# A change to a kernel

A Trainium2 kernel in Tile. Each change is traced through the code before it is run; then its result is given, and at the end why.

## The inputs

From the reference program:

~~~python
D_MODEL = 1024
BATCH = 1
SEQ = 512
DEPTH = 1
GRID_W = 64
CTX_LEN = 256
N_ADA = 9
FFN_HIDDEN = 2816
D_HYENA = 512
HYENA_N_PROJ = 3
SHORT_CONV_W = 3
FILTER_EMB_BANDS = 16
FILTER_EMB_DIM = 1 + 2 * FILTER_EMB_BANDS
FILTER_HIDDEN = 64
FILTER_INNER = 2
FILTER_OUT_SCALE = 0.02 * FILTER_HIDDEN ** -0.5
DECAY_TARGET = 1e-2
FAST_DECAY_PCT = 0.3
SLOW_DECAY_PCT = 1.5
N_DIFF_HEADS = 4
DIFF_HEAD_DIM = 64
D_DIFF = N_DIFF_HEADS * 2 * DIFF_HEAD_DIM
D_MIX = D_HYENA + D_DIFF
D_IN = HYENA_N_PROJ * D_HYENA + 3 * D_DIFF
ROPE_BASE = 10000.0
Q_BLOCK = 128
RMS_EPS = 1e-6
SUBLN_EPS = 1e-5
kernel_name = 'hybrid_hyena_diffattn_dit_layer'
_drawn_inputs = setup_inputs
def setup_inputs(seed: int = 0) -> dict:
    key = jax.random.key(seed)
    ks = jax.random.split(key, 24)
    def nrm(k, shape, s):
        return s * jax.random.normal(k, shape, jnp.float32)
    return {
        'x': nrm(ks[0], (BATCH, SEQ, D_MODEL), 1.0),
        'c': nrm(ks[1], (BATCH, D_MODEL), 1.0),
        'ctx': nrm(ks[2], (BATCH, CTX_LEN, D_MODEL), 1.0),
        'c_ctx': nrm(ks[3], (D_MODEL,), 1.0),
        'ada_w': nrm(ks[4], (DEPTH, D_MODEL, N_ADA * D_MODEL), 0.5 * D_MODEL ** -0.5),
        'ada_b': nrm(ks[5], (DEPTH, N_ADA * D_MODEL), 0.01),
        'norm_g': 1.0 + nrm(ks[6], (DEPTH, 3, D_MODEL), 0.02),
        'ffn_w_gate': nrm(ks[7], (DEPTH, 2, D_MODEL, FFN_HIDDEN), D_MODEL ** -0.5),
        'ffn_w_up': nrm(ks[8], (DEPTH, 2, D_MODEL, FFN_HIDDEN), D_MODEL ** -0.5),
        'ffn_w_down': nrm(ks[9], (DEPTH, 2, FFN_HIDDEN, D_MODEL), FFN_HIDDEN ** -0.5),
        'w_in': nrm(ks[10], (DEPTH, D_MODEL, D_IN), D_MODEL ** -0.5),
        'w_out': nrm(ks[11], (DEPTH, D_MIX, D_MODEL), D_MIX ** -0.5),
        'hyena_conv_w': nrm(ks[12], (DEPTH, SHORT_CONV_W, HYENA_N_PROJ * D_HYENA), SHORT_CONV_W ** -0.5),
        'hyena_conv_b': nrm(ks[13], (DEPTH, HYENA_N_PROJ * D_HYENA), 0.01),
        'filt_w1': nrm(ks[14], (DEPTH, FILTER_EMB_DIM, FILTER_HIDDEN), FILTER_EMB_DIM ** -0.5),
        'filt_b1': nrm(ks[15], (DEPTH, FILTER_HIDDEN), 0.1),
        'filt_w_inner': nrm(ks[16], (DEPTH, FILTER_INNER, FILTER_HIDDEN, FILTER_HIDDEN), FILTER_HIDDEN ** -0.5),
        'filt_b_inner': nrm(ks[17], (DEPTH, FILTER_INNER, FILTER_HIDDEN), 0.1),
        'filt_sin_freq': 1.0 + nrm(ks[18], (DEPTH, FILTER_HIDDEN), 0.02),
        'filt_w_out': nrm(ks[19], (DEPTH, FILTER_HIDDEN, 2 * D_HYENA), FILTER_OUT_SCALE),
        'hyena_bias': nrm(ks[20], (DEPTH, D_HYENA), 1.0),
        'diff_lambda': nrm(ks[21], (DEPTH, 4, DIFF_HEAD_DIM), 0.1),
        'diff_subln_g': 1.0 + nrm(ks[22], (DEPTH, 2 * DIFF_HEAD_DIM), 0.02),
        'final_g': 1.0 + nrm(ks[23], (D_MODEL,), 0.02),
    }
def setup_inputs(seed=0):
    import zlib
    import numpy as np
    out = dict(_drawn_inputs(seed))
    spreads = {}
    factors = {'ada_b': 3.94,
     'norm_g': 5.761,
     'hyena_conv_b': 8.0,
     'filt_w1': 2.822,
     'filt_b1': 8.0,
     'filt_b_inner': 8.0,
     'filt_sin_freq': 8.0,
     'filt_w_out': 2.951,
     'diff_subln_g': 64.0,
     'final_g': 8.087,
     'diff_lambda': 8.0}
    for name, (base, spread) in spreads.items():
        noise = np.random.default_rng([zlib.crc32(name.encode()), seed]).standard_normal(out[name].shape)
        drawn = base * np.exp(spread * noise) if base else spread * noise
        out[name] = __import__('jax').numpy.asarray(drawn.astype(out[name].dtype))
    for name, factor in factors.items():
        out[name] = (out[name] * factor).astype(out[name].dtype)
    return out
~~~

## The kernel

This version passes the check below. Parts that the changes do not touch are left out, as marked.

~~~python
import math
import numpy as np
import concourse.bass as bass
import concourse.tile as tile
from concourse import mybir
from concourse.masks import make_identity
from concourse._compat import with_exitstack
from contextlib import ExitStack
F32 = mybir.dt.float32
F32R = mybir.dt.float32r
AF = mybir.ActivationFunctionType
ALU = mybir.AluOpType
AX = mybir.AxisListType
PSUM = bass.MemoryType.PSUM
P = 128
D = 1024
KT = D // P
TL = 512
TC = 256
TT = TL + TC
FF = 2816
# ... lines 22 to 28 stand in the diff
DH = 512
HC = 256
NL = 512
HEADS = 4
EPS = 1e-6
SUB_EPS = 1e-5
LAM_INIT = 0.8 - 0.6 * math.exp(0.0)
ARENA_R, ARENA_R2, ARENA_F = 28672, 8192, 18496
GAP = 64
R2_AT = ARENA_R + GAP
# ... lines 39 to 47 left out
Gv Z G G Z G Z Z Z G Z Z Z G Cg I0 Dg I0 I1 T0 T0 I1 S0 Cg Dgv T0 C S0 C Cg C X0 S0 T1 T1 S1g X0 S0 T1 Y0 Q0
# ... lines 49 to 64 left out
class Arena:
# ... lines 66 to 70 left out
    def extend(self, ap, at, words):
        self.parts.append((at, at + words, ap))
        self.free = sorted(self.free + [(at, at + words, 0)])
    def view(self, a, b):
# ... lines 75 to 77 left out
        raise MemoryError("block across parts")
    def get(self, words, at=None):
        words = (words + 7) // 8 * 8
        small = words < SMALL and self.zone > 0
        best = None
        segs = self.free
        runs = []
        for s, e, t in segs:
            if runs and runs[-1][-1][1] == s:
                runs[-1].append((s, e, t))
            else:
                runs.append([(s, e, t)])
        for run in runs:
            lo, hi = run[0][0], run[-1][1]
            if hi - lo < words:
                continue
            for start in (lo, hi - words):
                t = max(tt for s, e, tt in run if s < start + words and e > start)
                inside = start >= self.words - self.zone and self.zone > 0
                key = (small != inside, hi - lo != words, t)
                if best is None or key < best[0]:
                    best = (key, start)
        if at is not None:
            cover = sum(max(0, min(e, at + words) - max(s, at)) for s, e, _ in segs)
            best = (None, at) if cover == words else None
        if best is None:
            raise MemoryError(f"arena: no {words} words in {segs}")
        a, b = best[1], best[1] + words
        rest = []
        for s, e, t in segs:
            if e <= a or s >= b:
                rest.append((s, e, t))
                continue
            if s < a:
                rest.append((s, a, t))
            if e > b:
                rest.append((b, e, t))
        self.free = sorted(rest)
        self.low = min(self.low, sum(e - s for s, e, _ in self.free))
        return Block(self, a, b)
    def put(self, *blocks):
        for b in blocks:
            ar = b.arena
            ar.clock += 1
            ar.free = sorted(ar.free + [(b.a, b.b, ar.clock)])
# ... lines 123 to 125 left out
    def v(self, *dims):
        n = math.prod(dims)
        assert n <= self.b - self.a
        ap = self.arena.view(self.a, self.a + n)
        if len(dims) == 1:
            return ap
        names = "abcde"[:len(dims)]
        kw = {x: d for x, d in zip(names[1:], dims[1:])}
        return ap.rearrange(f"p ({' '.join(names)}) -> p {' '.join(names)}", **kw)
class Ring:
    def __init__(self, arena, n, words):
        self.blocks = [arena.get(words) for _ in range(n)]
        self.i = 0
    def next(self):
        self.i += 1
        return self.blocks[(self.i - 1) % len(self.blocks)]
@with_exitstack
def dit_layer(ctx: ExitStack, tc: tile.TileContext, a, out):
    nc = tc.nc
# ... lines 145 to 155 stand in the diff
        s = PC[name][0] + i
        return prm[:, s:s + n]
    ident = const.tile([P, P], F32, name="ident")
    make_identity(nc, ident)
    ones_d = const.tile([P, P], F32, name="ones_d")
    V.memset(ones_d, 1.0 / D)
    ones_e = const.tile([P, P], F32, name="ones_e")
    V.memset(ones_e, 1.0 / P)
    eps_t = const.tile([P, 2], F32, name="eps_t")
    V.memset(eps_t[:, 0:1], EPS)
# ... lines 166 to 173 left out
    A = Arena(const.tile([P, ARENA_F], F32, name="arena_f"), ARENA_F, ZONE_F)
    R = Arena(const.tile([P, ARENA_R], F32R, name="arena_r"), ARENA_R)
    sL_b, sC_b = A.get(KT * TL), A.get(KT * TC)
    sL, sC = sL_b.v(KT, TL), sC_b.v(KT, TC)
    def s_seg(seg):
        t0, n, st = seg
        return sL[:, :, t0:t0 + n] if st == 0 else sC[:, :, t0 - TL:t0 - TL + n]
    r_raw, r_h, r_l = Ring(A, 2, 2048), Ring(R, 3, 1024), Ring(R, 3, 1024)
    aux = {"lo": V, "ew": G}
    def take(parts, word):
        name = word.rstrip("gvp")
        aux["plain"] = "p" in word[len(name):]
        aux["lo"], aux["ew"] = G if "g" in word[len(name):] else V, V if "v" in word[len(name):] else G
        next(parts[name])
        aux["lo"], aux["ew"] = V, G
    def split(hi, lo, src, eng=V):
        S.copy(hi, src)
        eng.tensor_tensor(out=lo, in0=src, in1=hi.bitcast(F32), op=ALU.subtract)
    def stream(src, width=1024):
        raw = r_raw.next()
        nc.sync.dma_start(raw.v(2 * width), src)
        res = []
        for c in range(2):
            h, l = r_h.next().v(width), r_l.next().v(width)
            split(h, l, raw.v(2, width)[:, c, :], aux["lo"])
            res.append((h, l))
        return res
    def mm3(out_, lh, ll, rh, rl, start, stop):
        T.matmul(out_, lh, rh, start=start, stop=False)
        T.matmul(out_, lh, rl, start=False, stop=False)
        T.matmul(out_, ll, rh, start=False, stop=stop)
    def finish_mods(j, st, src):
        s0 = PC["ada_b"][0] + 8 * j
        V.tensor_tensor(out=mod[:, st, j, :], in0=src, in1=prm[:, s0:s0 + 8], op=ALU.add)
        if j % 3 == 1:
            n = j // 3
            V.scalar_tensor_tensor(out=gsc[:, st, n, :], in0=mod[:, st, j, :], scalar=1.0,
                                   in1=pc("g", 8 * n, 8), op0=ALU.add, op1=ALU.mult)
        if j in (2, 8):
            V.tensor_scalar(out=hg[:, st, j // 8, :], in0=mod[:, st, j, :], scalar1=0.5, scalar2=None, op0=ALU.mult)
    def first_mods(ring, slots, rows):
        banks = []
        def products():
            for i in range(KT):
                t = bank1(f"ada_a{i}")
                banks.append(t)
                for c in range(2):
                    h, l = slots[c]
                    w = ring.next().v(1024)
# ... lines 223 to 226 left out
                    else:
                        split(h, l, w, aux["lo"])
                    for k in range(4):
                        for vec, x in terms:
                            T.matmul(t[0:4, 0:256], vec[:, 4 * c + k, :], x[:, 256 * k:256 * k + 256],
                                     start=c + k == 0 and x is terms[0][1], stop=c + k == 4 and x is terms[-1][1])
                    yield
        def places():
            for i in range(KT):
                t = banks[i]
                row, red_b = rows.next().v(256)[0:4], A.get(8)
                red = red_b.v(2, 4)[:, :, 0:2]
                S.copy(row, t[0:4, 0:256])
                for j in range(2):
                    T.transpose(t[:, 256 + 4 * j:260 + 4 * j], row[:, P * j:P * j + P], ident[0:4, 0:4])
                V.tensor_reduce(out=red, in_=t[:, 256:264].rearrange("p (j h s) -> p j s h", j=2, h=2),
                                axis=AX.X, op=ALU.add)
                for j in range(2):
                    V.tensor_scalar(out=mod[:, :, j, i], in0=red[:, j, :], scalar1=pc("ada_b", 8 * j + i),
                                    scalar2=None, op0=ALU.add)
                V.tensor_scalar(out=gsc[:, :, 0, i], in0=mod[:, :, 1, i], scalar1=1.0, scalar2=pc("g", i),
                                op0=ALU.add, op1=ALU.mult)
                A.put(red_b)
                yield
        return products(), places()
# ... lines 252 to 263 stand in the diff
        ring = Ring(A, 2, D)
        for j in js:
            streams = (0, 1) if j < 5 else (0,)
            acc_b = [A.get(D) for _ in streams]
            for k in range(KT):
                w = ring.next().v(D)
                nc.sync.dma_start(w, a["ada"][j - 2, :, k, :])
                for st in streams:
                    acc, sc = acc_b[st].v(D), cs[:, k, st:st + 1]
                    if k == 0:
# ... lines 274 to 284 stand in the diff
        r, t = rb.v(n), tb.v(n)
        e = eps_t[:, eps_col:eps_col + 1]
        S.activation(r, mean_ps, AF.Abs_reciprocal_sqrt, bias=e)
        V.scalar_tensor_tensor(out=t, in0=mean_ps, scalar=e, in1=r, op0=ALU.add, op1=ALU.mult)
        V.scalar_tensor_tensor(out=t, in0=t, scalar=-0.5, in1=r, op0=ALU.mult, op1=ALU.mult)
        V.scalar_tensor_tensor(out=r, in0=t, scalar=1.5, in1=r, op0=ALU.add, op1=ALU.mult)
        tmp.put(tb)
        return rb
    def rms_sum(seg, n_add=KT, tmp=A, eng=V):
        s, n = s_seg(seg), seg[1]
        acc_b, sq = tmp.get(n), [tmp.get(n) for _ in range(2)]
        S.activation(acc_b.v(n), s[:, 0, :], AF.Square)
        for k in range(1, KT):
            S.activation(sq[k % 2].v(n), s[:, k, :], AF.Square)
            if k < n_add:
                eng.tensor_tensor(out=acc_b.v(n), in0=acc_b.v(n), in1=sq[k % 2].v(n), op=ALU.add)
        return [acc_b] + (sq if n_add == KT else [sq[(KT - 1) % 2], sq[KT % 2]]), n_add
    def rms_rinv(seg, name, blocks, n_add, tmp=A):
        n = seg[1]
        m = bank1(f"ms_{name}")[:, :n]
        left = KT - n_add
        for i, b in enumerate(blocks[:1 + left]):
            T.matmul(m, ones_d, b.v(n), start=i == 0, stop=i == left)
        A.put(*blocks)
        return rinv_of(m, 0, n, tmp)
    def modulate(seg, nidx, uh, ul, k, y, rb):
        t0, n, st = seg
        sc, sh = gsc[:, st, nidx, k:k + 1], mod[:, st, 3 * nidx, k:k + 1]
        hi, lo = uh[:, k, t0:t0 + n], ul[:, k, t0:t0 + n]
        V.scalar_tensor_tensor(out=y, in0=s_seg(seg)[:, k, :], scalar=sc, in1=rb.v(n), op0=ALU.mult, op1=ALU.mult)
        S.activation(hi, y, AF.Identity, bias=sh)
        if aux["lo"] is V:
            V.scalar_tensor_tensor(out=lo, in0=y, scalar=sh, in1=hi.bitcast(F32), op0=ALU.add, op1=ALU.subtract)
        else:
            G.tensor_scalar(out=y, in0=y, scalar1=1.0, scalar2=sh, op0=ALU.mult, op1=ALU.add)
            G.tensor_tensor(out=lo, in0=y, in1=hi.bitcast(F32), op=ALU.subtract)
    def adaln(seg, nidx, u, name):
        n = seg[1]
        sums = rms_sum(seg)
        yield
        rb = rms_rinv(seg, name, *sums)
        yield
        ys = Ring(A, 3, n)
        for k in range(KT):
            y = ys.next().v(n)
            modulate(seg, nidx, *u(), k, y, rb)
            if k == KT - 1:
                A.put(rb, *ys.blocks)
# ... lines 333 to 350 left out
    def combine(t, lo, hi):
        eb = A.get(2 * HC)
        e = eb.v(2 * HC)
        S.copy(e, t[0])
        V.tensor_tensor(out=lo, in0=t[1], in1=e, op=ALU.add)
        V.tensor_tensor(out=hi, in0=e, in1=t[1], op=ALU.subtract)
        A.put(eb)
    flt = {}
    def filter_mlp():
        half = NL // 2
        flt["w"], h_b, h2_b = A.get(2 * DH), A.get(NL), A.get(half)
        tmp_b = [A.get(half) for _ in range(2)] + [A.get(3 * P)]
# ... lines 363 to 368 left out
        for i in range(3):
            z = bank1(f"flt_z{i}")[:, :half]
            T.matmul(z, ws[:, i, :], h, start=True, stop=True)
# ... lines 372 to 378 left out
            if i < 2:
                S.activation(h, x, AF.Sin)
            else:
                for j in range(2):
                    S.activation(h_b.v(2, half)[:64, j, :], x[64 * j:64 * j + 64], AF.Sin)
# ... lines 384 to 386 left out
    def filter_spectrum():
        m_b = [[R.get(1024, A_AT + 4096 + (2 * i + j) * 1024) for j in range(2)] for i in range(2)]
        fw = [[b.v(1024) for b in x] for x in m_b]
        raw = r_raw.blocks[1]
        nc.sync.dma_start(raw.v(2048), a["dft"][0])
        for i in range(2):
            split(fw[i][0], fw[i][1], raw.v(2, 1024)[:, i, :])
# ... lines 394 to 396 left out
        dec_r, hd_r, t_r, sp_r = Ring(A, 2, HC), Ring(A, 2, 2 * HC), Ring(A, 2, HC), Ring(A, 1, 4 * HC)
        for half in range(2):
            for lt in range(4):
                dec = dec_r.next().v(HC)
                nc.gpsimd.dma_start(dec, a["decay"][half, lt])
                hd = hd_r.next().v(2, HC)
                hp = bank1(f"flt_o{half}{lt}").rearrange("p (d c) -> p d c", d=2)
                T.matmul(hp, h[:, lt * P:(lt + 1) * P], wo[:, half], start=True, stop=True)
# ... lines 405 to 408 left out
                for i, op in enumerate((ALU.add, ALU.subtract)):
                    t = t_r.next().v(HC)
                    aux["ew"].tensor_tensor(out=t, in0=hd[:, 0, :], in1=hd[:, 1, :], op=op)
                    split(s_b[i][0].v(4, HC)[:, lt, :], s_b[i][1].v(4, HC)[:, lt, :], t)
                if half and lt == 3:
                    A.put(flt["h"], flt["w"], *dec_r.blocks, *hd_r.blocks, *t_r.blocks)
                yield
            for ft in range(2):
                t = dft_fwd(fw, lambda par, trig, m: [b.v(4, HC)[:, 2 * par + m, :] for b in s_b[trig]],
                            ft, [bank1(f"dft_k{half}{ft}{i}") for i in range(2)])
                sp_b = sp_r.next()
# ... lines 420 to 422 left out
                if half and ft:
                    A.put(*sp_r.blocks, *s_b[0], *s_b[1], *m_b[0], *m_b[1])
                yield
    def ffn(idx, n_tok, segs, tail_segs, u_b, uh, ul, places, wd_at, side, before_last, first):
        act_b = Ring(A, 2, n_tok)
        f0 = 0
        for g, nf in enumerate(GROUPS):
            last = g == len(GROUPS) - 1
            ah_b, al_b = [R.get(nf * n_tok, x) for x in places(g, nf)]
            ah, al = ah_b.v(nf, n_tok), al_b.v(nf, n_tok)
            for fi in range(nf):
                if f0 + fi < N_FIRST:
                    for _ in first:
                        pass
                    split(ah[:, fi, :], al[:, fi, :], late["act"].v(N_FIRST, n_tok)[:, fi, :])
# ... lines 438 to 441 left out
                t = bank2(f"gu{idx}{g}{fi}")
                pg, pu = t[:, 0:n_tok], t[:, 512:512 + n_tok]
                for m, pp in enumerate((pg, pu)):
                    wh, wl = [w.rearrange("p (k f) -> p k f", k=KT) for w in wgt[m]]
                    for t0, n, _ in segs:
                        for k in range(KT):
                            mm3(pp[:, t0:t0 + n], wh[:, k, :], wl[:, k, :],
                                uh[:, k, t0:t0 + n], ul[:, k, t0:t0 + n], k == 0, k == KT - 1)
                act = act_b.next().v(n_tok)
                S.activation(act, pg, AF.Silu)
                V.tensor_tensor(out=act, in0=pu, in1=act, op=ALU.mult)
                split(ah[:, fi, :], al[:, fi, :], act)
                side(f0 + fi)
            if last:
                A.put(*act_b.blocks)
            def down(i, wh, wl, d, seg):
                t0, n, st = seg
                t = bank1(f"dn{idx}{g}{i}{d}")[:, :n]
                for f in range(nf):
                    mm3(t, wh[:, f, :], wl[:, f, :], ah[:, f, t0:t0 + n], al[:, f, t0:t0 + n], f == 0, f == nf - 1)
                dst = s_seg(seg)[:, d, :]
                V.scalar_tensor_tensor(out=dst, in0=t, scalar=hg[:, st, idx, d:d + 1], in1=dst,
                                       op0=ALU.mult, op1=ALU.add)
            wsrc = [a["wd"][(f0 * P * D + dp * nf * P * 256):(f0 * P * D + (dp + 1) * nf * P * 256)]
                    .rearrange("(p x) -> p x", p=P) for dp in range(4)]
            if not last:
                for dp in range(4):
                    wgt = stream(wsrc[dp], nf * P)
                    for d2 in range(2):
                        wh, wl = [w.rearrange("p (f d) -> p f d", f=nf) for w in wgt[d2]]
                        d = 2 * dp + d2
                        for i, seg in enumerate(segs):
                            down(i, wh, wl, d, seg)
                A.put(ah_b, al_b)
            else:
                A.put(*u_b)
                wd_b = [R.get(nf * D, wd_at + i * nf * D) for i in range(2)]
                wdh, wdl = [b.v(4, 2, nf, P) for b in wd_b]
                for dp in range(4):
                    raw = r_raw.next()
                    nc.sync.dma_start(raw.v(2 * nf * P), wsrc[dp])
                    split(wdh[:, dp], wdl[:, dp], raw.v(2, nf, P))
                after = before_last()
                for i, seg in enumerate(tail_segs):
                    for d in range(KT):
                        if i and d == 0:
                            yield
                        down(i, wdh[:, d // 2, d % 2], wdl[:, d // 2, d % 2], d, seg)
# ... lines 490 to 494 left out
            f0 += nf
    def macaron1(u_b, uh, ul, pre, act_b, side, steps):
        NP0 = GROUPS1[0]
        x_b = [R.get(1024, A_AT + 12 * 2 * HT), R.get(1024, R2_AT + 6144), R.get(1024, R2_AT + 7168)]
        slots = [(b.v(2, 512)[:, 0, :], b.v(2, 512)[:, 1, :])
                 for b in x_b + r_h.blocks[::-1] + r_l.blocks[::-1]]
        NS = len(slots)
        ab = R.get(2 * 4 * TT, R2_AT)
        acts = {}
        def act_views(nf):
            return [ab.v(2, 4, TT)[:, i, 0:nf, :] for i in range(2)]
        acts[0] = act_views(NP0)
        ah, al = acts[0]
        for f in range(NP0):
            if f == 0:
                pg, pu = [t[:, :TT] for t in pre]
            else:
                wgt = stream(a["wgu0"][f])
                pg, pu = bank2(f"g0{f}")[:, :TT], bank2(f"u0{f}")[:, :TT]
                for m, pp in enumerate((pg, pu)):
                    wh, wl = [w.rearrange("p (k f) -> p k f", k=KT) for w in wgt[m]]
                    for t0, n, _ in (SEG_L, SEG_C):
# ... lines 517 to 527 stand in the diff
        b11, b12, b21, b22 = blk(0, 0), blk(0, 1), blk(1, 0), blk(1, 1)
# ... lines 529 to 561 stand in the diff
        for g, nf in enumerate(GROUPS1):
            last = g == len(GROUPS1) - 1
            if g:
                for pr in range(nf // 2):
                    for m in range(2):
                        units.append(a["wgu1"][(f0 - NP0) // 2 + pr, m])
                        order += [("p", (g, pr, m, j), len(units) - 1) for j in range(7)]
            n_d = min(KT, 2048 // (nf * P))
            for d in range(KT):
                if d % n_d == 0:
                    at = f0 * P * D + d * nf * P * P
                    units.append(a["wd1"][at:at + n_d * nf * P * P].rearrange("(p x) -> p x", p=P))
                order.append(("d", (g, nf, d, d % n_d), len(units) - 1))
            f0 += nf
        raws = {}
        def load(u):
            if u < len(units):
                raws[u] = r_raw.next()
                nc.sync.dma_start(raws[u].v(2048)[:, :units[u].shape[1]], units[u])
        s_r = [A.get(512) for _ in range(2)]
        sv = [b.v(512) for b in s_r]
        def source(i):
            kind, arg, u = order[i]
            if kind == "d":
                g, nf, d, dd = arg
                return raws[u].v(2048)[:, dd * nf * P:(dd + 1) * nf * P], []
            a11, a12, a21, a22 = [raws[u].v(4, 512)[:, k, :] for k in range(4)]
            j = arg[3]
            src = (a11, sv[1], a21, sv[0], a12, a22, sv[1])[j]
            sums = {1: [(sv[0], a21, a22, ALU.add), (sv[1], sv[0], a11, ALU.subtract)],
                    2: [(a21, a11, a21, ALU.subtract)], 6: [(sv[1], a12, sv[1], ALU.subtract)]}.get(j, [])
            return src, sums
# ... lines 594 to 597 left out
        def cast(i):
            u = order[i][2]
            if i == 0 or order[i - 1][2] != u:
                load(u + 1)
            src = source(i)[0]
            S.copy(slots[i % NS][0][:, :src.shape[1]], src)
        def low(i):
            src = source(i)[0]
            h, l = [w[:, :src.shape[1]] for w in slots[i % NS]]
            V.tensor_tensor(out=l, in0=src, in1=h.bitcast(F32), op=ALU.subtract)
# ... lines 608 to 616 stand in the diff
                terms = ((wh, bh), (wh, bl), (wl, bh))
# ... lines 618 to 668 stand in the diff
            for f in fs:
                mm3(t, wh[:, f, :], wl[:, f, :], ah[:, f, t0:t0 + n], al[:, f, t0:t0 + n], f == fs[0], f == fs[-1])
            return t
        def after_down(t, d, seg):
            dst = s_seg(seg)[:, d, :]
            V.scalar_tensor_tensor(out=dst, in0=t, scalar=hg[:, seg[2], 0, d:d + 1], in1=dst, op0=ALU.mult, op1=ALU.add)
        LA = NS - 1
        load(0)
        for i in range(LA):
# ... lines 678 to 690 stand in the diff
            if kind == "p":
# ... lines 692 to 728 stand in the diff
    SEG_L, SEG_C = (0, TL, 0), (TL, TC, 1)
    SEG_A, SEG_B = (0, TL // 2, 0), (TL // 2, TL // 2, 0)
    S.activation(cs.rearrange("p k s -> p s k"), pc("c", 0, 16).rearrange("p (s k) -> p s k", s=2), AF.Silu)
    split(cs4[:, :, 0:2], cs4[:, :, 2:4], cs)
    S.copy(cs0[:, :, 0:2], cs)
# ... lines 734 to 740 stand in the diff
        spare = r_raw.blocks[1]
        ada_ring.blocks += [Block(A, spare.a + i * 1024, spare.a + (i + 1) * 1024) for i in range(2)]
        y_r = [Ring(E, 2, TL), Ring(E, 2, TC)]
        slots = [(r_h.blocks[2].v(1024), r_l.blocks[2].v(1024)), [b.v(KT * TT)[:, KT * TT - 1024:] for b in u_b]]
        first = {}
        def load_x():
            for i in range(2):
                nc.sync.dma_start(sL[:, 4 * i:4 * i + 4, :], a["xT"][:, 4 * i:4 * i + 4, :])
                yield
            nc.sync.dma_start(sC, a["ctxT"])
            yield
        def first_norm(i):
            seg = (SEG_L, SEG_C)[i]
            sums = rms_sum(seg, tmp=E, eng=aux["ew"])
            yield
            rb = rms_rinv(seg, f"a{i}", *sums, tmp=E)
            yield
            for k in range(KT):
                y = y_r[i].next().v(seg[1])
# ... lines 760 to 764 left out
        def first_tile(i):
            t0, n, _ = (SEG_L, SEG_C)[i]
            for k in range(KT):
                for m in range(2):
                    if m not in first:
                        first[m] = bank2(f"gu0{m}")
                    wh, wl = first["w"][m]
                    mm3(first[m][:, t0:t0 + n], wh[:, k, :], wl[:, k, :], uh[:, k, t0:t0 + n], ul[:, k, t0:t0 + n],
                        k == 0, k == KT - 1)
                yield
        prods, places = first_mods(ada_ring, slots, rows)
        parts = {"x": load_x(), "A": prods, "M": places, "P": filter_mlp(), "R0": first_norm(0), "R1": first_norm(1),
                 "E": first_weights(), "f0": first_tile(0), "f1": first_tile(1), "B": spec}
        for word in START.split():
            take(parts, word)
        for name, g in parts.items():
            assert name == "B" or next(g, 0) == 0, name
    R.extend(ctx.enter_context(tc.tile_pool(name="late", bufs=1)).tile([P, ARENA_R2], F32R, name="arena_r2"),
             R2_AT, ARENA_R2)
    steps = ada_steps(ADA)
    def side(f):
        for _ in range(SIDE[f] if f < len(SIDE) else 0):
# ... lines 787 to 793 stand in the diff
    u_b = [R.get(KT * TT, U_AT + i * KT * TT) for i in range(2)]
    uh, ul = u_b[0].v(KT, TT), u_b[1].v(KT, TT)
    def proj(pp, h, l, t0, n):
        h, l = [w.rearrange("p (k f) -> p k f", k=KT) for w in (h, l)]
        for k in range(KT):
            mm3(pp, h[:, k, :], l[:, k, :], uh[:, k, t0:t0 + n], ul[:, k, t0:t0 + n], k == 0, k == KT - 1)
    yhy_d = dram.tile([4, P, TL], F32, name="yhy_d")
    def hy_tile(i, wgt, dst):
        t = bank1(f"hy_ps{i}")
        proj(t, wgt[0], wgt[1], 0, TL)
        w0 = PC["conv_w"][0]
        S.activation(dst, t, AF.Identity, scale=prm[:, w0 + 12 + i:w0 + 13 + i], bias=pc("conv_b", i))
        V.scalar_tensor_tensor(out=dst[:, 1:], in0=t[:, :TL - 1], scalar=prm[:, w0 + i:w0 + i + 1],
                               in1=dst[:, 1:], op0=ALU.mult, op1=ALU.add)
        V.scalar_tensor_tensor(out=dst[:, :TL - 1], in0=t[:, 1:], scalar=prm[:, w0 + 24 + i:w0 + 25 + i],
                               in1=dst[:, :TL - 1], op0=ALU.mult, op1=ALU.add)
    dft_b = {}
    def dft_load():
        for n, at in (("e", A_AT), ("o", A_AT + 4096), ("t", A_AT + 6144)):
            dft_b[n] = [R.get(1024, at), R.get(1024, at + 1024)]
        raw = r_raw.next()
        nc.sync.dma_start(raw.v(2048), a["dft"][0])
        for i, n in enumerate("eo"):
            split(dft_b[n][0].v(1024), dft_b[n][1].v(1024), raw.v(2, 1024)[:, i, :], aux["lo"])
        yield
        raw = r_raw.next()
        nc.sync.dma_start(raw.v(2048)[:, 0:1024], a["dft"][1][:, 0:1024])
        split(dft_b["t"][0].v(1024), dft_b["t"][1].v(1024), raw.v(2048)[:, 0:1024], aux["lo"])
        yield
    hy = {0: {}, 1: {}}
    def hy_in(half):
# ... lines 825 to 827 left out
        for c2 in range(2):
            ct = 2 * half + c2
            x_b = [A.get(TL) for _ in range(2)]
# ... lines 831 to 837 left out
    def hy_fwd(half):
# ... lines 839 to 842 left out
        for e in range(2):
            t = bank1(f"ut{half}{e}")
            for lt in range(2):
                for c2 in range(2):
                    T.transpose(t[:, lt * HC + c2 * P:lt * HC + (c2 + 1) * P],
                                uc[:, c2, e, lt * P:(lt + 1) * P], ident)
            split(ut_b[0].v(2, 2 * HC)[:, e], ut_b[1].v(2, 2 * HC)[:, e], t)
        yield
        h["t"] = []
        for ft in range(2):
            fw = [[b.v(1024) for b in dft_b[n]] for n in "eo"]
            t = bank2(f"dft_u{half}{ft}")
# ... lines 855 to 859 left out
    def hy_spec(half):
# ... lines 861 to 863 left out
        for ft in range(2):
            k_b, u_b2 = [A.get(4 * HC) for _ in range(2)]
# ... lines 866 to 872 left out
            for i in range(2):
# ... lines 874 to 876 left out
                V.tensor_tensor(out=us[:, i, 0, :], in0=tm[:, 0, 0, :], in1=tm[:, 0, 1, :], op=ALU.subtract)
# ... lines 878 to 880 left out
            V.tensor_tensor(out=gf[:, 1, :], in0=yf[:, 0, :], in1=yf[:, 1, :], op=ALU.subtract)
            split(gh[:, ft], gl[:, ft], gf, aux["lo"])
# ... lines 883 to 892 left out
    def hy_out(half):
# ... lines 894 to 897 left out
        for c2 in range(2):
# ... lines 899 to 901 left out
            t = bank1(f"y_ps{ct}").rearrange("p (e m) -> p e m", e=2)
# ... lines 903 to 925 left out
    def rotated(t, x):
# ... lines 927 to 929 left out
        S.copy(raw, t)
        V.tensor_tensor(out=x, in0=t, in1=rope[:, 0, :], op=ALU.mult)
        V.stream_shuffle(sw, raw, mask)
        aux["ew"].tensor_tensor(out=sw, in0=sw, in1=rope[:, 1, :], op=ALU.mult)
        V.tensor_tensor(out=x, in0=x, in1=sw, op=ALU.add)
        A.put(raw_b, sw_b)
    def qk(hd):
# ... lines 937 to 940 left out
        t = bank1(f"q_ps{hd}")
# ... lines 942 to 945 left out
        heads[hd].append(A.get(TT))
        k = heads[hd][1].v(TT)
        t, tc_ = bank1(f"k_ps{hd}"), bank1(f"kc_ps{hd}")[:, :TC]
# ... lines 949 to 951 left out
        S.copy(k[:, TL:], tc_)
        yield
    def values(c):
# ... lines 955 to 958 left out
        for t2 in range(3):
            t = bank1(f"v_ps{c}{t2}").rearrange("p (a f) -> p a f", a=2)
# ... lines 961 to 965 left out
            split(vh[:, 2 * t2:2 * t2 + 2, :], vl[:, 2 * t2:2 * t2 + 2, :], t)
            yield
    def stack_qk(hd):
        q, k = heads[hd][0].v(TL), heads[hd][1].v(TT)
        stk[hd] = [R.get(2048, STK_AT[hd] + 2048 * s) for s in range(2)]
        for s in range(2):
            b = stk[hd][s].v(2048)
            qt, k1, k2 = b[:, 0:TL], b[:, TL:TL + TT], b[:, TL + TT:]
            r, o = slice(64 * s, 64 * s + 64), slice(64 - 64 * s, 128 - 64 * s)
            S.copy(qt[r], q[r])
            V.tensor_tensor(out=qt[o], in0=q[r], in1=qt[r].bitcast(F32), op=ALU.subtract)
            S.copy(k1[r], k[r])
            V.tensor_tensor(out=k2[r], in0=k[r], in1=k1[r].bitcast(F32), op=ALU.subtract)
# ... lines 979 to 983 left out
    def lam_prep():
# ... lines 985 to 988 left out
        V.tensor_tensor(out=lp, in0=lam_in[:, :, 0, :], in1=lam_in[:, :, 1, :], op=ALU.mult)
        V.tensor_reduce(out=l8[:, 0:2], in_=lp, axis=AX.X, op=ALU.add)
        S.activation(l8[:, 2:4], l8[:, 0:2], AF.Exp)
        late["nlam"] = l8[:, 4:5]
        V.scalar_tensor_tensor(out=late["nlam"], in0=l8[:, 3:4], scalar=-LAM_INIT, in1=l8[:, 2:3],
                               op0=ALU.add, op1=ALU.subtract)
        late["p"] = [Ring(A, 4, TT), Ring(A, 2, TT)]
        late["a"] = [R.get(1024, R2_AT + 6144 + 1024 * i) for i in range(2)]
        late["z"] = Ring(A, 4, 8)
        yield
    pr, zs = {}, {}
    def scores(hd, qt):
        z = zs[hd, qt] = late["z"].next().v(8)
        pr[hd, qt] = []
        for s in range(2):
            b = stk[hd][s].v(2048)
            qs, kh, kl = b[:, qt * P:(qt + 1) * P], b[:, TL:TL + TT], b[:, TL + TT:]
            sc = bank2(f"sc{hd}{qt}{s}")
            for b in range(2):
                o = sc[:, 512 * b:512 * b + 384]
                T.matmul(o, qs, kh[:, 384 * b:384 * b + 384], start=True, stop=False)
                T.matmul(o, qs, kl[:, 384 * b:384 * b + 384], start=False, stop=True)
            scv = sc.rearrange("p (b w) -> p b w", b=2)[:, :, :384]
            V.tensor_reduce(out=z[:, 4 + s:5 + s], in_=scv, axis=AX.XY, op=ALU.max)
            V.tensor_scalar(out=z[:, 6 + s:7 + s], in0=z[:, 4 + s:5 + s], scalar1=-scale, scalar2=None,
                            op0=ALU.mult)
            pt = late["p"][s].next()
            S.activation(pt.v(2, 384), scv, AF.Exp, scale=scale, bias=z[:, 6 + s:7 + s],
                         accum_out=z[:, s:s + 1])
            pr[hd, qt].append(pt.v(TT))
# ... lines 1019 to 1021 left out
    def weights(hd, qt):
        z, (p0, p1) = zs[hd, qt], pr[hd, qt]
        V.reciprocal(z[:, 2:4], z[:, 0:2])
        V.tensor_tensor(out=z[:, 3:4], in0=z[:, 3:4], in1=late["nlam"], op=ALU.mult)
# ... lines 1026 to 1032 left out
    def attend(hd, half):
        vh, vl = [b.v(6, 256) for b in v_b[hd // 2]]
        e = slice((hd % 2) * P, (hd % 2 + 1) * P)
        t = bank1(f"o_ps{hd}{half}")[:, :256]
        for g in range(3):
            tr = bank1(f"tr{hd}{half}{g}")
            for kt in range(2):
                for q in range(2):
                    T.transpose(tr[:, kt * 256 + q * P:kt * 256 + (q + 1) * P],
                                pr[hd, 2 * half + q][0][:, (2 * g + kt) * P:(2 * g + kt + 1) * P], ident)
            b = late["a"][0]
            late["a"].reverse()
            ah, al = b.v(2, 512)[:, 0, :], b.v(2, 512)[:, 1, :]
            split(ah, al, tr)
            for kt in range(2):
                k = 2 * g + kt
                mm3(t, vh[:, k, e], vl[:, k, e], ah[:, kt * 256:kt * 256 + 256], al[:, kt * 256:kt * 256 + 256],
                    k == 0, k == 5)
            if g == 2:
                o_b[hd, half] = A.get(256)
                S.copy(o_b[hd, half].v(256), t)
# ... lines 1054 to 1057 left out
    def head_norm(hd, half):
        if half not in yat:
# ... lines 1060 to 1064 left out
        S.activation(sq, o, AF.Square)
        m = bank1(f"om{hd}{half}")[:, :256]
        T.matmul(m, ones_e, sq, start=True, stop=True)
# ... lines 1068 to 1070 left out
        V.tensor_tensor(out=sq, in0=rb.v(256), in1=o, op=ALU.mult)
        aux["ew"].tensor_scalar(out=sq, in0=sq, scalar1=pc("subg"), scalar2=1.0 - LAM_INIT, op0=ALU.mult, op1=ALU.mult)
        split(yh[:, hd, :], yl[:, hd, :], sq, aux["lo"])
# ... lines 1074 to 1077 left out
        V.scalar_tensor_tensor(out=dst, in0=t, scalar=mod[:, 0, 5, d:d + 1], in1=dst, op0=ALU.mult, op1=ALU.add)
    def yhy_load():
        late["yhy"] = [R.get(4 * TL, A_AT + 4096 + i * 4 * TL) for i in range(2)]
        yhy_h, yhy_l = [b.v(4, TL) for b in late["yhy"]]
        for c in range(2):
            raw = r_raw.next()
            for ct in range(2):
                nc.sync.dma_start(raw.v(4, TL)[:, ct, :], yhy_d[2 * c + ct])
            split(yhy_h[:, 2 * c:2 * c + 2, :], yhy_l[:, 2 * c:2 * c + 2, :], raw.v(4, TL)[:, 0:2, :], aux["lo"])
        late["users"] = 2
        yield
    def wo(group, half):
        seg = (SEG_A, SEG_B)[half]
# ... lines 1091 to 1094 left out
        for rw in range(2):
            res = stream(a["wout"][group, rw])
            for c, wgt in enumerate(res):
                wh, wl = [w.rearrange("p (d k f) -> p d k f", d=2, k=4) for w in wgt]
                for d2 in range(2):
                    d = 4 * rw + 2 * c + d2
                    t = bank1(f"wo{group}{half}{d}")[:, :256]
# ... lines 1102 to 1118 left out
        for t0, n, _ in (SEG_A, SEG_B):
# ... lines 1120 to 1133 left out
        for i, _ in enumerate(adaln(SEG_C, 1, lambda: (uh, ul), "b1")):
# ... lines 1135 to 1164 left out
    steps = ada_steps(range(8, 9))
    def before1():
        def after(i):
# ... lines 1168 to 1170 left out
            sums = rms_sum(seg, KT - i)
# ... lines 1172 to 1187 left out
    for _ in ffn(1, TL, [SEG_L], [SEG_A, SEG_B], u_b, uh, ul,
                 lambda g, nf: (A_AT, A_AT + nf * TL), R2_AT, lambda f: [next(steps, None) for _ in range(4)], before1, parts["F"]):
# ... lines 1190 to 1219 left out
        ax, half, j = d // 32, (d % 32) // 16, d % 16
# ... lines 1221 to 1228 left out
    def put(name, v):
        prm[:v.shape[0], PC[name][0]:PC[name][1]] = v
# ... lines 1231 to 1255 left out
        for nf in groups:
# ... lines 1257 to 1287 left out
~~~

## The check

Each version is built for the chip and then run in the instruction-level simulator with its race detector on. The run must end, and the outputs must be finite and agree with the reference within bounds. A version can fail by a data race, a semaphore race, a deadlock, NaN or inf, wrong values, a read of memory that it has not written, or a refusal by the build. The simulator fills memory that was never written with NaN and refuses most reads of bytes that still belong to an earlier tile. Tile gives a tile its slot at its first write; tiles of one tag take their slots in the order in which the code first writes them, while other ready work may be reordered; a deadlock over slots is found when the kernel is built. The race detector takes semaphore waits and drains, with what follows from them, as order. Queue order serves between TensorE's matmuls and transposes, except in the row-tile case below; on another engine it does not order a compute instruction's write after an earlier compute instruction's read, whatever the distance. It also counts as data races, when nothing orders them, two engines on one PSUM bank and 32-partition quadrant, reads included; two matmuls from different row tiles of one tiling mode into one bank and quadrant; and two Pool instructions in which different Q7 cores both read or both write the same 16 partitions, the cores being counted from each operand's start partition. A wait on an engine's compute instruction covers its earlier compute instructions. Most reads of SBUF or PSUM bytes last written under another tensor's name are refused, padding included.

## Change 1, to the kernel above

~~~diff
--- before.py
+++ after.py
@@ -22,7 +22,7 @@
 NFT = FF // P
 GROUPS = (5, 6, 7, 4)
 GROUPS1 = (4, 2, 4, 4, 4, 4)
-PACE = {"p": 0.2, 2: 0.35, 4: 1.6}
+PACE = {"p": (0, .15, .2, .25, .3, .45), "d": (0, .4, 1.4, 1.5, 1.7, 0)}
 HT = TT // 2
 ADA = range(2, 8)
 N_FIRST = 2
@@ -145,11 +145,18 @@
     V, S, G, T = nc.vector, nc.scalar, nc.gpsimd, nc.tensor
     const = ctx.enter_context(tc.tile_pool(name="const", bufs=1))
     dram = ctx.enter_context(tc.tile_pool(name="dram", bufs=1, space=bass.MemoryType.DRAM))
-    ps = ctx.enter_context(tc.tile_pool(name="ps", bufs=1, space=PSUM))
+    banks = {"n": (2, 4)}
+    def new_banks(name, *n):
+        if "ctx" in banks:
+            banks["ctx"].close()
+        banks["ctx"], banks["n"] = ExitStack(), n
+        banks["ps"] = banks["ctx"].enter_context(tc.tile_pool(name=name, bufs=1, space=PSUM))
+    ctx.callback(lambda: banks["ctx"].close())
+    new_banks("ps0", 2, 4)
     def bank2(name):
-        return ps.tile([P, 1024], F32, tag="two", name=name, bufs=2)
+        return banks["ps"].tile([P, 1024], F32, tag="two", name=name, bufs=banks["n"][0])
     def bank1(name):
-        return ps.tile([P, 512], F32, tag="one", name=name, bufs=4)
+        return banks["ps"].tile([P, 512], F32, tag="one", name=name, bufs=banks["n"][1])
     prm = const.tile([P, NPC], F32, name="prm")
     nc.sync.dma_start(prm, a["prm"])
     def pc(name, i=0, n=1):
@@ -252,12 +259,10 @@
     def ada_sum(j, st, acc):
         red_b = A.get(KT)
         red = red_b.v(KT)
-        for half in range(2):
-            pt = bank1(f"ada_ps{j}_{st}{half}")
-            for n in range(4):
-                T.transpose(pt[:, n * P:(n + 1) * P], acc[:, (4 * half + n) * P:(4 * half + n + 1) * P], ident)
-            V.tensor_reduce(out=red[:, 4 * half:4 * half + 4], in_=pt.rearrange("p (n k) -> p n k", k=P),
-                            axis=AX.X, op=ALU.add)
+        pt = bank2(f"ada_ps{j}_{st}")
+        for n in range(KT):
+            T.transpose(pt[:, n * P:(n + 1) * P], acc[:, n * P:(n + 1) * P], ident)
+        V.tensor_reduce(out=red, in_=pt.rearrange("p (n k) -> p n k", k=P), axis=AX.X, op=ALU.add)
         finish_mods(j, st, red)
         A.put(red_b)
     def ada_steps(js):
@@ -274,11 +279,11 @@
                         V.tensor_scalar(out=acc, in0=w, scalar1=sc, scalar2=None, op0=ALU.mult)
                     else:
                         V.scalar_tensor_tensor(out=acc, in0=w, scalar=sc, in1=acc, op0=ALU.mult, op1=ALU.add)
-                    yield
+                    yield ""
             for st in streams:
+                yield "sum"
                 ada_sum(j, st, acc_b[st].v(D))
                 A.put(acc_b[st])
-                yield
         A.put(*ring.blocks)
     def rinv_of(mean_ps, eps_col, n, tmp=A):
         rb, tb = tmp.get(n), tmp.get(n)
@@ -517,11 +522,12 @@
                         for k in range(KT):
                             mm3(pp[:, t0:t0 + n], wh[:, k, :], wl[:, k, :],
                                 uh[:, k, t0:t0 + n], ul[:, k, t0:t0 + n], k == 0, k == KT - 1)
-            act = act_b.next().v(TT)
+            act = act_b.v(2, TT)[:, f % 2, :]
             S.activation(act, pg, AF.Silu)
             V.tensor_tensor(out=act, in0=pu, in1=act, op=ALU.mult)
             split(ah[:, f, :], al[:, f, :], act)
             side(f)
+        new_banks("ps1", 4, 0)
         t_b = [[R.get(4 * HT, A_AT + (2 * i + j) * 4 * HT) for j in range(2)] for i in range(3)]
         def blk(kh, th):
             return [w[:, 4 * kh:4 * kh + 4, HT * th:HT * th + HT] for w in (uh, ul)]
@@ -529,33 +535,34 @@
         t1, t2, t3 = [[b.v(4, HT) for b in x] for x in t_b]
         t4 = b12
         def token_sums():
-            z_ = A.get(2 * HT)
-            x, y, z = [b.v(2, HT) for b in act_b.blocks + [z_]]
-            def sub(eng, o, p, q, op=ALU.subtract):
+            x, z = act_b.v(4, HT)[:, 0:2, :], act_b.v(4, HT)[:, 2:4, :]
+            def sub(o, p, q, op=ALU.subtract):
                 p, q = [w.bitcast(F32) if w.dtype == F32R else w for w in (p, q)]
-                eng.tensor_tensor(out=o, in0=p, in1=q, op=op)
+                V.tensor_tensor(out=o, in0=p, in1=q, op=op)
+            y_ = A.get(2 * HT)
+            y = y_.v(2, HT)
             for q in range(2):
                 c = slice(2 * q, 2 * q + 2)
                 p11, p12, p21, p22 = [[w[:, c, :] for w in b] for b in (b11, b12, b21, b22)]
-                sub(G, z, p12[1], p11[1])
-                sub(V, x, p12[0], p11[0])
-                sub(G, y, p22[0], p12[0])
-                sub(V, x, x, z, ALU.add)
+                sub(x, p12[0], p11[0])
+                sub(z, p12[1], p11[1])
+                sub(x, x, z, ALU.add)
                 split(t1[0][:, c, :], t1[1][:, c, :], x)
                 yield
-                sub(G, z, p22[1], p12[1])
-                sub(V, x, p22[0], x)
-                sub(V, x, x, p22[1], ALU.add)
+                sub(x, p22[0], x)
+                sub(x, x, p22[1], ALU.add)
                 split(t2[0][:, c, :], t2[1][:, c, :], x)
                 yield
-                sub(V, y, y, z, ALU.add)
-                split(t3[0][:, c, :], t3[1][:, c, :], y)
+                sub(z, p22[0], p12[0])
+                sub(y, p22[1], p12[1])
+                sub(z, z, y, ALU.add)
+                split(t3[0][:, c, :], t3[1][:, c, :], z)
+                yield
+                sub(x, p21[0], x)
+                sub(x, x, p21[1], ALU.add)
+                split(t4[0][:, c, :], t4[1][:, c, :], x)
                 if q:
-                    A.put(z_)
-                yield
-                sub(V, x, p21[0], x)
-                sub(V, x, x, p21[1], ALU.add)
-                split(t4[0][:, c, :], t4[1][:, c, :], x)
+                    A.put(y_)
                 yield
         units, order = [], []
         f0, done = 0, 0
@@ -608,9 +615,9 @@
         st = {}
         def product(g, pr, m, j, slot):
             if j == 0:
-                st["ab"], st["cd"] = bank2(f"ab{g}{pr}{m}"), bank2(f"cd{g}{pr}{m}")
-            at = (0, 1, 2, 3, 0, 2, 3)[j]
-            o = st["cd" if at > 1 else "ab"][:, 512 * (at % 2):512 * (at % 2) + HT]
+                st["ab"], st["dc"] = bank2(f"ab{g}{pr}{m}"), bank2(f"dc{g}{pr}{m}")
+            at = (0, 1, 3, 2, 0, 3, 2)[j]
+            o = st["dc" if at > 1 else "ab"][:, 512 * (at % 2):512 * (at % 2) + HT]
             bh, bl = (b11, t2, t3, t1, b21, t4, b22)[j]
             wh, wl = [w.rearrange("p (k f) -> p k f", k=4) for w in slot]
             for k in range(4):
@@ -618,51 +625,42 @@
                 for n, (w, b) in enumerate(terms):
                     T.matmul(o, w[:, k, :], b[:, k, :], start=j < 4 and k + n == 0, stop=k == 3 and n == 2,
                              skip_group_check=True)
-        def after_product(g, pr, m, j, banks):
-            pa, pb, pc_, pd = [banks[i // 2][:, 512 * (i % 2):512 * (i % 2) + HT] for i in range(4)]
-            act = [b.v(2, HT) for b in act_b.blocks]
+        def after_product(g, pr, m, j, ab, dc):
+            pa, pb, pd, pc_ = [x[:, 512 * i:512 * i + HT] for x in (ab, dc) for i in range(2)]
+            act = act_b.v(4, HT)
             ah, al = acts[g]
-            def out(i, t, src=None):
-                o = act[i][:, t, :]
+            def out(o, src):
                 if m == 0:
-                    S.activation(o, o if src is None else src, AF.Silu)
+                    S.activation(o, src, AF.Silu)
                 else:
                     V.tensor_tensor(out=o, in0=src, in1=o, op=ALU.mult)
-            def add(i, t, p, q):
-                if m == 0:
-                    V.tensor_tensor(out=act[i][:, t, :], in0=p, in1=q, op=ALU.add)
-                    out(i, t)
-                else:
-                    w = st["w_r"].next().v(HT)
-                    V.tensor_tensor(out=w, in0=p, in1=q, op=ALU.add)
-                    out(i, t, w)
             if "u_r" not in st:
-                st["u_r"], st["w_r"] = Ring(A, 2, HT), Ring(A, 2, HT)
-            u_r, w_r = st["u_r"], st["w_r"]
+                st["u_r"], st["w"] = Ring(A, 2, HT), A.get(2 * HT)
+            w = st["w"].v(2, HT)
             if j == 0:
-                st["u"] = u_r.next().v(HT)
+                st["u"] = st["u_r"].next().v(HT)
                 S.copy(st["u"], pa)
             elif j == 1:
                 V.tensor_tensor(out=st["u"], in0=pb, in1=st["u"], op=ALU.add)
             elif j == 2:
-                st["w"] = act[1][:, 1, :] if m == 0 else w_r.next().v(HT)
-                V.tensor_tensor(out=st["w"], in0=pc_, in1=st["u"], op=ALU.add)
+                st["c22"] = w[:, 0, :] if m else act[:, 3, :]
+                V.tensor_tensor(out=st["c22"], in0=pc_, in1=st["u"], op=ALU.add)
             elif j == 3:
-                V.tensor_tensor(out=st["w"], in0=pd, in1=st["w"], op=ALU.add)
-                out(1, 1, st["w"])
+                V.tensor_tensor(out=st["c22"], in0=pd, in1=st["c22"], op=ALU.add)
+                out(act[:, 3, :], st["c22"])
             elif j == 4:
-                out(0, 0, pa)
-            elif j == 5:
-                add(1, 0, pc_, st["u"])
+                out(act[:, 0, :], pa)
+            elif j == 6:
+                o = w if m else act[:, 1:3, :]
+                V.tensor_tensor(out=o, in0=dc.rearrange("p (b w) -> p b w", b=2)[:, :, :HT],
+                                in1=st["u"].unsqueeze(1).to_broadcast([P, 2, HT]), op=ALU.add)
+                out(act[:, 1:3, :], o)
                 if m:
-                    split(ah[:, 2 * pr + 1, :], al[:, 2 * pr + 1, :], act_b.blocks[1].v(TT))
-            else:
-                add(0, 1, pd, st["u"])
-                if m:
-                    split(ah[:, 2 * pr, :], al[:, 2 * pr, :], act_b.blocks[0].v(TT))
-        def down(g, nf, d, slot, seg):
+                    for i in range(2):
+                        split(ah[:, 2 * pr + i, :], al[:, 2 * pr + i, :], act_b.v(2, TT)[:, i, :])
+        def down(g, nf, d, slot, seg, bank):
             t0, n, strm = seg
-            t = bank1(f"dn0{g}{d}{strm}")[:, :n]
+            t = bank[:, t0:t0 + n]
             ah, al = acts[g]
             wh, wl = [w[:, :nf * P].rearrange("p (f d) -> p f d", f=nf) for w in slot]
             fs = [f for i in range(nf // 2) for f in (2 * i + 1, 2 * i)] if g else range(nf)
@@ -678,13 +676,14 @@
             sums_of(i)
             cast(i)
             low(i)
-        sums, paced = token_sums(), [0.0]
+        sums, paced = token_sums(), [0.0, ""]
         pending, n = None, len(order)
-        def pace(share):
+        def pace(share, sums):
             paced[0] += share
-            while paced[0] >= 1:
+            while paced[0] >= 1 and (sums or paced[1] != "sum"):
                 paced[0] -= 1
-                next(steps, None)
+                paced[1] = next(steps, "")
+                sums = False
         for i, (kind, arg, u) in enumerate(order):
             last = kind == "d" and arg[0] == len(GROUPS1) - 1
             slot = slots[i % NS]
@@ -692,37 +691,39 @@
                 if arg[3] == 0:
                     acts[arg[0]] = act_views(GROUPS1[arg[0]])
                 product(*arg, slot)
-                post = lambda arg=arg, banks=(st["ab"], st["cd"]): after_product(*arg, banks)
+                post = lambda arg=arg, ab=st["ab"], dc=st["dc"]: after_product(*arg, ab, dc)
             else:
                 g, nf, d, _ = arg
                 if pending and d == 0:
                     pending()
                     pending = None
-                ts = [(down(g, nf, d, slot, seg), d, seg) for seg in ((SEG_L,) if last else (SEG_L, SEG_C))]
+                bank = bank2(f"dn{g}{d}")
+                ts = [(down(g, nf, d, slot, seg, bank), d, seg) for seg in ((SEG_L,) if last else (SEG_L, SEG_C))]
                 post = lambda ts=ts: [after_down(*x) for x in ts]
+            if pending:
+                pending()
             ahead = i + LA
             if ahead < n:
                 cast(ahead)
                 sums_of(ahead + 1)
-            if pending:
-                pending()
-            if ahead < n:
                 low(ahead)
             pending = post
             if kind == "d" and arg[0] == 0:
                 next(sums, None)
             elif not last:
-                pace(PACE["p" if kind == "p" else arg[1]])
+                pace(PACE[kind][arg[0]], kind == "d" or arg[3] in (2, 5))
         pending()
-        for _ in steps:
-            raise ValueError("modulations left")
+        left = sum(1 for _ in steps)
+        if left:
+            raise ValueError(f"{left} modulation steps left")
         assert next(sums, 0) == 0
-        A.put(*st["u_r"].blocks, *st["w_r"].blocks, *s_r, *act_b.blocks)
+        A.put(*st["u_r"].blocks, st["w"], *s_r, act_b)
         R.put(*u_b, *[b for x in t_b for b in x])
+        new_banks("ps2", 2, 4)
         yield
         for i in range(n - KT, n):
             g, nf, d, _ = order[i][1]
-            after_down(down(g, nf, d, slots[i % NS], SEG_C), d, SEG_C)
+            after_down(down(g, nf, d, slots[i % NS], SEG_C, bank2(f"dnc{d}")), d, SEG_C)
             if d == KT - 1:
                 R.put(ab, *x_b)
             yield
@@ -734,7 +735,7 @@
     u_b = [R.get(KT * TT, U_AT + i * KT * TT) for i in range(2)]
     uh, ul = u_b[0].v(KT, TT), u_b[1].v(KT, TT)
     spec = filter_spectrum()
-    act_b = Ring(A, 2, TT)
+    act_b = A.get(2 * TT)
     with tc.tile_pool(name="early", bufs=1) as early:
         E = Arena(early.tile([P, ARENA_R2], F32, name="arena_e"), ARENA_R2)
         ada_ring, rows = Ring(E, 3, 1024), Ring(E, 1, 256)
@@ -787,7 +788,7 @@
             next(spec)
         if f == len(SIDE) - 1:
             assert next(spec, 0) == 0
-        for _ in range((2, 6, 6, 4)[f]):
+        for _ in range((3, 6, 6, 3)[f]):
             next(steps)
     rest = macaron1(u_b, uh, ul, [first[m] for m in range(2)], act_b, side, steps)
     next(rest)
~~~

### Trace

1. Hunks, in order.
   - `PACE`: tuples indexed by group.
   - `ps` becomes `banks["ps"]`, reopened by `new_banks` as ps0 (2 "two", 4 "one"), ps1 (4, 0), ps2 (2, 4).
   - `ada_sum`: one `bank2` tile instead of two `bank1` tiles.
   - `ada_steps`: `yield ""` after each product, `yield "sum"` before each `ada_sum`; the yield after it goes.
   - `macaron1`: `act_b` is one block of 2*TT words; `new_banks("ps1", 4, 0)` comes after the first tiles.
   - `token_sums`: all on V, with x and z inside `act_b` and y its own block.
   - `product`: tile `dc` replaces `cd`, with its halves swapped.
   - `after_product`: joint work at j == 6, a `w` block, a broadcast of u.
   - `down`: slices one `bank2` tile. `pace` gains the sums flag. `pending()` moves before `cast(ahead)`.
   - The end: the count of left steps, puts, ps2.
   - `side`: step counts (2,6,6,4) become (3,6,6,3).

2. PSUM sizes. ps0: 2 tiles of 4 KiB and 4 of 2 KiB are 8 banks. ps1: 4 of 4 KiB are 8. ps2: 8 again. The Trainium skill gives 8 banks of 2 KiB per partition, so each fits when its predecessor is closed, and `banks["ctx"].close()` runs before the next pool is entered. Does anything call `bank1` while its count is 0? Between ps1 and ps2 run `product`, `down`, `ada_sum`, all with `bank2`; `spec` must have ended in `side` by `assert next(spec, 0) == 0`. No caller is left.

3. `ada_sum`: 8 transposes of 128 columns fill 1024 fp32 columns, that is both banks, each transpose inside one bank. The reduce reads [P, 8, 128] and writes `red` of 8. Its one tensor input is in PSUM, which V may read. Shapes agree.

4. `ada_steps`, by hand. The `yield ""` stands at the indentation of `acc, sc = ...`, inside `for st in streams`, so it runs once per (k, st). For j = 2, `streams` is (0, 1): 8 * 2 = 16 product yields, then two "sum" yields, 18 in all. For j = 3 and 4 also 18; for 5, 6, 7 it is 8 + 1 = 9. The total is 54 + 27 = 81, as before.

5. Where does the 18th yield stand now? Before: yield 17 came after `ada_sum(2, 0, ...)`, yield 18 after `ada_sum(2, 1, ...)`. Now yield 17 precedes `ada_sum(2, 0)`. The 18th `next` runs `ada_sum(2, 0)` and stops at `yield "sum"` ahead of `ada_sum(2, 1)`. A 19th `next` is needed for that one.

6. How many are taken before macaron1's downs? `side(f)` runs for f = 0..3, with 3, 6, 6, 3: cumulative 3, 9, 15, 18. The old counts gave 2, 8, 14, 18. So at the end of the first tiles `ada_sum(2, 1)` has not been issued. `steps = ada_steps(ADA)` is created just before `side`, and no other printed line advances it there.

7. Who advances it next? The main loop begins with group 0. Its `order` entries are only ("d", ...) because `if g:` skips products for g = 0. For them `if kind == "d" and arg[0] == 0: next(sums, None)` is taken, and `pace` is not called. The setup loop over LA calls `sums_of`, `cast` and `low`, none of which the printed lines show touching `steps`. So the first `pace` is at i = 8, after that iteration's `pending()`.

8. What reads the missing result? For i = 0..7, `last` is false, so `ts` covers SEG_L and SEG_C, and `after_down` uses `scalar=hg[:, seg[2], 0, d:d + 1]`. SEG_C is `(TL, TC, 1)`, so seg[2] = 1 and the operand is hg[:, 1, 0, d]. At i = 1 `pending()` issues the read for d = 0; at i = 4 that for d = 3; at i = 8 that for d = 7, still ahead of `pace`. All eight columns are read.

9. Who writes hg[:, 1, 0, :]? `finish_mods`, with `if j in (2, 8)` and index j // 8 = 0, st = 1: only `ada_sum(2, 1)`. `first_mods` writes `mod` for j = 0, 1 and `gsc`, never `hg`. j = 8 writes index 1. The creation of `hg` lies in lines left out, and no printed line fills it. Can Tile move the later write forward? It follows dependencies in the code's order: a read before a write is kept as such. The bytes are therefore unwritten at the read. NaN would be multiplied into `dst` = `sC[:, d, :]` and spread through the context tokens.

10. Steps left: 63 remain after 18. Shares from g = 1: 2.1 + 3.2, 5.6 + 11.2, 7 + 12, 8.4 + 13.6, 12.6 sum to 75.7. The gate holds shares over, and j = 2, 5 and every d reopen it. The `left` count reaches 0, and the final sum runs inside the exhausted `next` or the count itself.

11. For `product`, index map (0,1,3,2,0,3,2): `ab` holds pa, pb; `dc` holds pd at 0 and pc_ at 512. `start` is set for j < 4 only, each first in its own bank; j = 4, 5, 6 accumulate on them. At j = 2 the product goes to at = 3, that is pc_, and the post reads pc_; j = 3 reads pd. At j = 6 `dc` is [pd, pc_], added to u, giving act[1:3] = token 1 of output 0 and token 0 of output 1: the order that `act_b.v(2, TT)` needs. One PSUM input and one SBUF input on V are legal.

12. A post of product j, for j = 0 to 4, reads one bank while the next product writes another: j = 0 reads bank 0 while j = 1 writes bank 1; where the bank is reused, Tile adds the wait by tracking accesses. `down` writes columns 0:512 and 512:768, one bank each; `after_down` reads written columns only.

13. `token_sums`: t1 = p12 - p11 (high and low); x then gives p22 - t1 in two steps; z = p22 - p12 in both parts; t4 = p21 - t2. The values match the removed code. `act_b` is shared with later products, ordered by Tile.

14. Arena A: the unsummed acc of 1024 words is now held through group 0. The totals stay below the later peak with two accs, but fragmentation depends on left-out constants and cannot be formed.

15. Weighing: the certain fault on every schedule is step 8, the read of hg[:, 1, 0, :] ahead of its only writer, because 18 steps no longer finish j = 2. A refusal for arena space is possible but unsupported. The forecast is a read of never-written memory, whose visible sign would be NaN in the context stream.

Verdict before the run: it reads memory that it has not written, or goes out of bounds (chance of passing: 4 in 100).

### Result

The version read memory that it had not written, or went out of bounds.

~~~text
RuntimeError: Attempt to read data for sbuf tensor hg_83 (id: 16) accessed memory that's uninitialized
~~~

## Trying a fix

Step 8 found this fault: `hg_83` in the message is the tile `hg`, whose columns hg[:, 1, 0, :] the context downs of group 0 read unwritten. Steps 5 and 6 give the count: 18 steps, 19 needed. This repair supplies the nineteenth before `side` ends.

~~~diff
--- before.py
+++ after.py
@@ -789,5 +789,5 @@
         if f == len(SIDE) - 1:
             assert next(spec, 0) == 0
-        for _ in range((3, 6, 6, 3)[f]):
+        for _ in range((3, 6, 6, 4)[f]):
             next(steps)
     rest = macaron1(u_b, uh, ul, [first[m] for m in range(2)], act_b, side, steps)
~~~

The nineteenth `next` runs `ada_sum(2, 1)` under ps0, so hg[:, 1, 0, :] is written before any down. It then takes both sums of j = 3, 2048 words, ahead of `s_r` and `y_`. The known blocks total 18432 of 18496 words at the later peak, so a fragmented arena A is the main risk. The 62 steps left fit the 75.7 shares. Chance of passing: 72 in 100.

The patched version was refused by the build.

~~~text
MemoryError: arena: no 768 words in [(6528, 6656, 27), (6656, 6664, 14), (6664, 6712, 10), (6712, 6720, 26), (11200, 11584, 30), (11584, 11840, 29)]
  line 704, in macaron1: pending()
  line 694, in <lambda>: post = lambda arg=arg, ab=st["ab"], dc=st["dc"]: after_product(*arg, ab, dc)
  line 638, in after_product: st["u_r"], st["w"] = Ring(A, 2, HT), A.get(2 * HT)
  line 104, in get: raise MemoryError(f"arena: no {words} words in {segs}")
~~~

### A second try, on top of the first

The first cause stands, but its patch fell short: the build stops before the read can be tested again. The nineteenth `next` also took both sums of j = 3. When `after_product` first runs, arena A holds sL and sC 6144, r_raw 4096, `ring` 2048, `act_b` 1536, those sums 2048, `s_r` 1024 and `u_r` 768: 17664 of 18496 words. The 832 left match the message, but lie as 192 words (6528 to 6720) and 640 (11200 to 11840), so `A.get(2 * HT)` finds no 768 together. The count 4 set this off. With 3, the build passed. The repair has to write hg[:, 1, 0, :] within eighteen steps and leave every get and put in that order, so that sum's reduction is issued before its yield and lands in its own accumulator.

~~~diff
--- before.py
+++ after.py
@@ -257,7 +257,5 @@
                 yield
         return products(), places()
-    def ada_sum(j, st, acc):
-        red_b = A.get(KT)
-        red = red_b.v(KT)
+    def ada_sum(j, st, acc, red):
         pt = bank2(f"ada_ps{j}_{st}")
         for n in range(KT):
@@ -265,5 +263,4 @@
         V.tensor_reduce(out=red, in_=pt.rearrange("p (n k) -> p n k", k=P), axis=AX.X, op=ALU.add)
         finish_mods(j, st, red)
-        A.put(red_b)
     def ada_steps(js):
         ring = Ring(A, 2, D)
@@ -282,6 +279,12 @@
                     yield ""
             for st in streams:
+                acc, early = acc_b[st].v(D), j == 2 and st == 1
+                if early:
+                    ada_sum(j, st, acc, acc[:, 0:KT])
                 yield "sum"
-                ada_sum(j, st, acc_b[st].v(D))
+                red_b = A.get(KT)
+                if not early:
+                    ada_sum(j, st, acc, red_b.v(KT))
+                A.put(red_b)
                 A.put(acc_b[st])
         A.put(*ring.blocks)
@@ -789,5 +792,5 @@
         if f == len(SIDE) - 1:
             assert next(spec, 0) == 0
-        for _ in range((3, 6, 6, 4)[f]):
+        for _ in range((3, 6, 6, 3)[f]):
             next(steps)
     rest = macaron1(u_b, uh, ul, [first[m] for m in range(2)], act_b, side, steps)
~~~

The eighteenth `next` now issues both sums of j = 2, so hg[:, 1, 0, :] is written before the group 0 downs. Yields stay 81, and arena A sees the gets and puts of the version that built. The reduce writes eight columns that the transposes have read, an order Tile keeps, and the accumulator is held until its put. The bank2 tile moves from ps1 to ps0, which has two slots. What remains is a fault hidden behind the first. Chance of passing: 84 in 100.

The patched version passed the check.

The run confirms that this patch clears both faults; nothing was run on a chip. It cures the read: the only writer is now issued ahead of it. It gives up uniformity: one sum is a special case, its reduction lies in its accumulator, and its `red_b` is reserved unused. A separate yield ahead of `acc_b = [A.get(D) for _ in streams]` for j = 3, and not for j = 2, with the count 4, is another place to mend, untested. The second try's "has to" is therefore too strict: the runs do not show that a repair must finish within eighteen steps or keep every get and put in that order.

## Why change 1 failed

The rule is in the code and the checker's terms: a read issued before its only printed writer finds unwritten bytes. Before the change the yield followed `ada_sum`, so eighteen steps finished j = 2.

The first try showed a second rule: `get` skips a run when `hi - lo < words`, so a block needs adjacent words, whatever the free total. The moment at which a generator takes its blocks is thus part of the layout.

Not run on a chip: `hg` would hold whatever the bytes held, so the context tokens would most likely be wrong.

The trace in hindsight. The forecast was right. Steps 5 to 9 decided it.

False: step 15, "whose visible sign would be NaN in the context stream", and with it the sentence of step 9 that "NaN would be multiplied into `dst`"; the run stopped at the refused read of `hg_83`.

Step 2's close rests on `SIDE`, whose length is left out. Step 7 rests on the unprinted body of `sums_of`, and step 9 on the unprinted creation of `hg`; the message confirms that nothing had filled what was read. The arena doubt of step 14 is settled for the failing version, since the build placed it; the first try's refusal shows that the concern with fragmentation was sound. So is the `left` count of step 10, whose `ValueError` would have stopped the build. Steps 11 to 13 were not tested past the fault by this run; the patched version, which keeps those lines, passed.

To carry over. When a change moves a generator's yield across the work it paces, recount which work the caller's fixed number of steps completes, and compare it with the first reader of that work's result; an unchanged total does not settle that. Before adding a step, check which blocks it takes as well.
